# Differential attention and state-space mixer block with normalization and feed-forward

A Trainium2 kernel in Tile, and a series of changes to it. Each change is traced through the code, then its result is given.

The kernel projects the inputs to queries, keys, values and state-space inputs, runs attention and a batched state-space scan with a gated output, and then passes four row blocks through an output projection, a layer norm and a squared-ReLU feed-forward. Most fp32 operands are split into high and low float32r parts, and `mm3` forms each product from three PE matmuls into a PSUM bank. Python generators mix the phases: `interleave` steps one generator at a ratio to another, which fixes the order of instructions in the code, while DRAM scratch tensors carry data between phases. Tile pools with a fixed number of slots per tag hold weights, activations and PSUM sums, and Tile orders reuse of a slot after the last access of its earlier tile.

## The inputs

The reference program's inputs, by name, type and shape:

~~~text
x_prompt: float32 [1, 2048, 1024]
x_sample: float32 [1, 64, 1024]
cache_k: float32 [1, 1, 1024, 8, 64]
cache_v: float32 [1, 1, 1024, 8, 64]
state_ssm_re: float32 [1, 1, 32, 64]
state_ssm_im: float32 [1, 1, 32, 64]
w_in: float32 [1, 1024, 2048]
lambda_q1: float32 [1, 32]
lambda_k1: float32 [1, 32]
lambda_q2: float32 [1, 32]
lambda_k2: float32 [1, 32]
subln_g: float32 [1, 64]
ssm_a_re: float32 [1, 32, 64]
ssm_a_im: float32 [1, 32, 64]
ssm_log_dt: float32 [1, 32]
ssm_b_re: float32 [1, 32, 64, 16]
ssm_b_im: float32 [1, 32, 64, 16]
ssm_c_re: float32 [1, 32, 16, 64]
ssm_c_im: float32 [1, 32, 16, 64]
ssm_d: float32 [1, 32, 16]
w_glu: float32 [1, 512, 1024]
b_glu: float32 [1, 1024]
w_out: float32 [1, 1024, 1024]
ln1_g: float32 [1, 1024]
ln1_b: float32 [1, 1024]
w_up: float32 [1, 1024, 4096]
w_down: float32 [1, 4096, 1024]
ln2_g: float32 [1, 1024]
ln2_b: float32 [1, 1024]
~~~

## The kernel

This version passes the check below. Parts that the changes do not touch are left out, as marked.

~~~python
import math
from itertools import chain
from contextlib import ExitStack
import numpy as np
import concourse.bacc as bacc
import concourse.bass as bass
import concourse.tile as tile
from concourse import mybir
from concourse.bass_utils import run_bass_kernel_spmd
F32 = mybir.dt.float32
F32R = mybir.dt.float32r
I32 = mybir.dt.int32
AF = mybir.ActivationFunctionType
ALU = mybir.AluOpType
AX = mybir.AxisListType
PSUM = bass.MemoryType.PSUM
DRAM = bass.MemoryType.DRAM
D = 1024
SEQ = 2048
DEC = 64
PAST = 1024
NT = SEQ + 2 * DEC
NL = NT // 128
AW = 512
NH = 8
HD = 64
NMAP = 16
G = 32
PS = 64
C = 16
T = 8
JP = SEQ // T
NJ = JP + 1 + DEC // T
DFF = 4096
ALPHA = 2.0 ** 0.25
LAM_INIT = 0.8 - 0.6 * math.exp(0.0)
SM_SCALE = 32.0 ** -0.5
EPS = 1e-5
NEG = -1.0e30
SSM_HG = 8
SSM_LAG = 8
ZB = 1
UB = 2
R0 = 8.0
R1 = 10.0
PSB = 2
GB = 2
RATES = [24, 145, 150, 200]
RC = 0.0
IB = 2
QB = 2
R5 = 130
R6 = 4
R7 = 0.75
LATE = 2
NHS = 2
NHT = 2
# ... lines 58 to 60 left out
CKB = 1
CK0 = 6
U7 = 3
WGB = 2
PARTS = [1, 0, 0, 0]
A0S = 0
U8 = 0
VVB = 2
VB = 2
U5, U6 = 2, 0
HIP = 200000
PU, PD, *APB = 1, 2, 2, 2, 1
MB = 2
EB = 1
EARLY = 1
U1, U2, U4 = 2, 3, 0
LN_E = 'pd'
LN_E2 = 'dp'
LN_E3 = 'pd'
LN_E4 = 'pd'
GF = 3
GO, GO3 = [[int(c) for c in x] for x in '44,332'.split(',')]
HL = 3
HB3 = 3
LG3 = 2
DL_E = 'pp'
HL_E = 'ppd'
EV = 0
HH_E = 'd'
GBF = 2
NH_E = 'd'
RAWB, UPB, DNB, RB, HB = 3, 2, 4, 1, 5
GC = math.sqrt(2.0 / math.pi)
CHUNK_BLOCKS = [(b * 2, 2 if b < 7 else 3) for b in range(8)]
SC = 1024
D1 = 1
KROWS = 99
ABUF = [5, 3, 9, 2, 3]
class K:
    pass
def blk_cols(b):
    t0, n = CHUNK_BLOCKS[b]
    return t0 * 128, min(n * 128, SEQ + DEC - t0 * 128)
def build(nc, tc, io, ctx):
    k = K()
    sync, act, dve, pool, pe = nc.sync, nc.scalar, nc.vector, nc.gpsimd, nc.tensor
    XLO = (pool, dve)
    eng = lambda c: {"p": pool, "d": dve, "a": act}[c]
    LNE, LNE2, LNE3, LNE4 = ([eng(c) for c in e] for e in (LN_E, LN_E2, LN_E3, LN_E4))
    DLO, HLO, NHE, HHE = [eng(c) for c in DL_E], [eng(c) for c in HL_E], eng(NH_E), eng(HH_E)
    def dma(out, in_):
        f = lambda a: a.bitcast(F32) if a.dtype == F32R else a
        sync.dma_start(out=f(out), in_=f(in_))
    def split(dst_hi, dst_lo, src, hi_eng=None, lo_eng=None):
        if (hi_eng or act) is act:
            act.activation(out=dst_hi, in_=src, func=AF.Copy)
        else:
            hi_eng.tensor_copy(out=dst_hi, in_=src)
        (lo_eng or dve).tensor_tensor(out=dst_lo, in0=src, in1=dst_hi.bitcast(F32), op=ALU.subtract)
    def mm3(ps, lh, ll, rh, rl, start, stop):
        pe.matmul(ps, lhsT=lh, rhs=rh, start=start, stop=False)
        pe.matmul(ps, lhsT=lh, rhs=rl, start=False, stop=False)
        pe.matmul(ps, lhsT=ll, rhs=rh, start=False, stop=stop)
    def tt(e, out, a, b, op):
        e.tensor_tensor(out=out, in0=a, in1=b, op=op)
    def rsqrt(sp, out, x, shape, tag):
        u = sp.tile([128] + shape[1:], F32, tag=tag + "u", name="rs_u")[:shape[0]]
        y = sp.tile([128] + shape[1:], F32, tag=tag + "y", name="rs_y")[:shape[0]]
# ... lines 129 to 134 left out
    def exp_exact(sp, out, x, shape, tag):
        n = sp.tile(shape, F32, tag=tag + "n", name="ex_n")
        r = sp.tile(shape, F32, tag=tag + "r", name="ex_r")
        p = sp.tile(shape, F32, tag=tag + "p", name="ex_p")
        ni = sp.tile(shape, I32, tag=tag + "i", name="ex_i")
# ... lines 140 to 154 left out
    def sincos(sp, s_out, c_out, x, shape, tag):
        n = sp.tile(shape, F32, tag=tag + "n", name="sc_n")
        r = sp.tile(shape, F32, tag=tag + "r", name="sc_r")
        r2 = sp.tile(shape, F32, tag=tag + "q", name="sc_q")
        sg = sp.tile(shape, F32, tag=tag + "g", name="sc_g")
        p = sp.tile(shape, F32, tag=tag + "p", name="sc_p")
# ... lines 161 to 185 left out
    dr = ctx.enter_context(tc.tile_pool(name="scr", bufs=1, space=DRAM))
    def scratch(name, shape, dt=F32):
        return dr.tile(shape, dt, name=name)
    QS = scratch("s_q", [AW, 3, NT], F32R)
    KS = scratch("s_k", [AW, 3, SEQ], F32R)
    KC = scratch("s_kc", [AW, 3, PAST + DEC], F32R)
    QPARTS, KPARTS = ((0, 2), (1,)), ((0, 1), (2,))
    VS = scratch("s_v", [NH, 128, NL, 2, HD], F32R)
    VC = scratch("s_vc", [NH, 128, PAST // 128, 2, HD], F32R)
    KMS, QMS = (scratch("s_" + n, [3, 1024], F32R) for n in ("km", "qm"))
    US = scratch("s_u", [AW, T, NJ])
    GY = scratch("s_gy", [AW, T, NJ])
    KP = scratch("s_kp", [C, G, 240])
    OS = scratch("s_o", [NT, AW])
    MS = [scratch("s_mxh", [D, NT], F32R), scratch("s_mxl", [D, NT], F32R)]
    X1 = scratch("s_x1", [NT, D])
    XT = [scratch("s_x1h", [D, NT], F32R), scratch("s_x1l", [D, NT], F32R)]
    cst = ctx.enter_context(tc.tile_pool(name="cst", bufs=1, side="left"))
    ident = cst.tile([128, 128], F32, name="ident")
    dma(out=ident, in_=io["ident"])
    sg08 = cst.tile([128, HD], F32, name="sg08")
    neglam = cst.tile([128, 1], F32, name="neglam")
    def load_w(st, wh, wl, c0, n, eng):
        for kk in range(8):
            for c in range(0, n, 512):
                raw = st.tile([128, 512], F32, tag="wr", name="wr")
                dma(out=raw, in_=io["w_in"][kk * 128:(kk + 1) * 128, c0 + c:c0 + c + 512])
                split(wh[:, kk, c:c + 512], wl[:, kk, c:c + 512], raw, lo_eng=eng)
    def masks(st):
        for i, dst in enumerate((KMS, QMS)):
            m0 = st.tile([3, 512], F32, tag="wr", name="mk0")
            m1 = st.tile([3, 512], F32R, tag="mk1", name="mk1", bufs=1)
            dma(out=m0, in_=io["mask"][i])
            dve.tensor_copy(out=m1, in_=m0)
            for c in range(0, 1024, 512):
                dma(out=dst[:, c:c + 512], in_=m1)
    def load_x(xp, b):
        n = 256 if b < 8 else 128
        h = xp.tile([128, 8, 256], F32R, tag="xh", name="xh")
        l = xp.tile([128, 8, 256], F32R, tag="xl", name="xl")
        for q in range(4):
            raw = xp.tile([128, 2, 256], F32, tag="xr", name="xr")
            dma(out=raw[:, :, :n], in_=io["xT"][q * 256:(q + 1) * 256, b * 256:b * 256 + n].rearrange("(k p) n -> p k n", p=128))
            split(h[:, 2 * q:2 * q + 2, :n], l[:, 2 * q:2 * q + 2, :n], raw[:, :, :n], lo_eng=XLO[(b + q) % len(XLO)])
        return h, l
    def split_v(vv, v):
        split(vv[:, :, 0], vv[:, :, 1], v.rearrange("p (h d) -> p h d", d=HD), hi_eng=dve, lo_eng=pool)
    def proj_uv(wu, wv, xp, x0, c2):
        op = c2.enter_context(tc.tile_pool(name="ouv", bufs=2, side="right"))
        pm = c2.enter_context(tc.tile_pool(name="pmu", bufs=4, space=PSUM, side="right"))
        ut = op.tile([128, 4, T, NJ], F32, name="ut", bufs=1)
        pool.memset(ut[:, :, :, JP:JP + 1], 0.0)
        def rows(x, w, t, nr, name):
            ps = pm.tile([128, 512], F32, tag="pv", name=name)
            s = slice(t * 128, t * 128 + nr)
            for kk in range(8):
                mm3(ps[:nr], x[0][:, kk, s], x[1][:, kk, s], w[0][:, kk], w[1][:, kk], kk == 0, kk == 7)
            r = op.tile([128, 512], F32, tag="v", name="v", bufs=VB)
            act.activation(out=r[:nr], in_=ps[:nr], func=AF.Copy)
            return r
        def u_block(b, x):
            for c in range(4):
                ps = pm.tile([128, 512], F32, tag="pu", name="pu")
# ... lines 249 to 253 left out
        def u_sample(x):
            r = rows(x, wu, 0, DEC, "pus")
            ps = pm.tile([128, 512], F32, tag="pu", name="put").rearrange("p (c n) -> p c n", c=4)[:, :, :DEC]
# ... lines 257 to 262 left out
        def v_block(b, x):
# ... lines 264 to 270 left out
            for q in range(2):
                vv = op.tile([128, 4, 2, 2, HD], F32R, tag="vv", name="vv", bufs=VVB)
# ... lines 273 to 292 left out
    def proj_qk(wq, wk, xp, x0, c2):
        op = c2.enter_context(tc.tile_pool(name="o1", bufs=2, side="right"))
        pm = c2.enter_context(tc.tile_pool(name="pm1", bufs=QB, space=PSUM, side="right"))
        pt = c2.enter_context(tc.tile_pool(name="pt1", bufs=2, space=PSUM, side="right"))
        cs = op.tile([128, 2, NL, 8], F32, name="cs", bufs=1)
        dma(out=cs[:, 0], in_=io["cos8"])
        dma(out=cs[:, 1], in_=io["sin8"])
        def transposes(src, dst, parts, ncol, c0):
            ps = pt.tile([128, 4, 128], F32, tag="pt", name="pt")
            for c in range(4):
                pe.transpose(out=ps[:, c, :], in_=src[:, c * 128:(c + 1) * 128], identity=ident)
            h = op.tile([128, 4, 128], F32R, tag="tph", name="tph")
            l = op.tile([128, 4, 128], F32R, tag="tpl", name="tpl")
# ... lines 306 to 311 left out
        for i in range(NL):
# ... lines 313 to 318 left out
            qk = op.tile([128, 1024], F32, tag="qk", name="qk")
            for cg, (wh, wl) in ((1, wk), (0, wq)):
                ps = pm.tile([128, 512], F32, tag="pm", name="pm")
# ... lines 322 to 325 left out
            ra = op.tile([128, 32, 8], F32, tag="ra", name="ra", bufs=1)
            rb = op.tile([128, 32, 8], F32, tag="rb", name="rb", bufs=1)
# ... lines 328 to 335 left out
            def pend(qk=qk, i=i, r0=r0):
                transposes(qk[:, 0:512], QS, QPARTS, 128, r0)
                if i < 16:
                    transposes(qk[:, 512:1024], KS, KPARTS, 128, r0)
                else:
                    transposes(qk[:, 512:1024], KC, KPARTS, 64, PAST)
# ... lines 342 to 344 left out
    def cache_keys(c2):
        op = c2.enter_context(tc.tile_pool(name="ck", bufs=CKB, side="right"))
        for i in range(PAST // 128):
            raw = op.tile([128, 512], F32, tag="ckr", name="cvr")
            dma(out=raw, in_=io["cv"][i * 128:i * 128 + 128, :])
            for q, t_ in enumerate("hl"):
                vv = op.tile([128, 4, 2, HD], F32R, tag="ck" + t_, name="cvv")
                split_v(vv, raw[:, q * 256:q * 256 + 256])
                dma(out=VC.rearrange("h p i e d -> p i h (e d)")[:, i, q * 4:q * 4 + 4], in_=vv.rearrange("p h e d -> p h (e d)"))
            if i % 2:
                yield
        for c in range(4):
            for hf in range(2):
                h = op.tile([128, 512], F32R, tag="ckh", name="ckh")
                l = op.tile([128, 512], F32R, tag="ckl", name="ckl")
                rr, cc = slice(c * 128, (c + 1) * 128), slice(hf * 512, hf * 512 + 512)
                raw = op.tile([128, 512], F32, tag="ckr", name="ckr")
                dma(out=raw, in_=io["ckT"][rr, cc])
                split(h, l, raw, hi_eng=pool, lo_eng=pool)
                for t_, js in zip((h, l), KPARTS):
                    for j in js:
                        dma(out=KC[rr, j, cc], in_=t_)
                yield
    def lam_setup(sp):
        lq = sp.tile([128, 4, 32], F32, name="lq")
        dma(out=lq, in_=io["lamv"])
        pr = sp.tile([128, 2, 32], F32, name="lpr")
        tt(dve, pr, lq[:, 0:2, :], lq[:, 2:4, :], ALU.mult)
        sm = sp.tile([128, 2], F32, name="lsm")
        dve.tensor_reduce(out=sm, in_=pr, axis=AX.X, op=ALU.add)
        ex = sp.tile([128, 2], F32, name="lex")
# ... lines 376 to 380 left out
    def attn_pools(c2, bufs, pb):
        a = K()
        p = lambda n, b, **kw: c2.enter_context(tc.tile_pool(name="a" + n, bufs=b, side="right", **kw))
# ... lines 384 to 386 left out
        a.fold = p("c", 1).tile([128, HD], F32, name="fold")
        tt(dve, a.fold, ident[:, 0:HD], ident[:, HD:128], ALU.add)
        return a
    def load_maps(a, h, ksrc, nk, q0, nq):
        kt, qt = [], []
        for m in range(2):
            r = slice((2 * h + m) * 32, (2 * h + m) * 32 + 32)
            qt.append(a.qp.tile([KROWS, 512], F32R, tag="q", name="qst"))
# ... lines 395 to 397 left out
            for c0 in range(0, nk, 1024):
                n = min(nk - c0, 1024)
                t = a.kp.tile([KROWS, 1024], F32R, tag="k", name="kst") if n > 64 else a.k2.tile([KROWS, 64], F32R, tag="k%d" % m, name="ks2")
# ... lines 401 to 404 left out
    def aux(a):
        return a.pt.tile([128, 512], F32, tag="t", name="aux")[:, 0:256]
    class Unit:
# ... lines 408 to 423 left out
        def rows(self, k_):
            return min(128, self.nk - k_ * 128)
        def keys(self, m, rows, c0, c1):
            return self.head()[0][m][c0 // 1024][0:rows, c0 % 1024:(c1 - 1) % 1024 + 1]
        def bank(self, t, m, b):
            a, nr = self.a, self.nr
            qst = self.head()[1]
            if m == 0 and b == 0:
                if self.r is None:
                    self.r = a.mp.tile([128, 2, 2], F32, tag="r", name="r")
                self.mx = a.mp.tile([128, 2, 4], F32, tag="mx", name="mx")
                self.ls = a.mp.tile([128, 2, 2], F32, tag="ls", name="ls")
                self.nm = a.mp.tile([128, 2], F32, tag="nm", name="nm")
            c0, c1 = b * 512, min(b * 512 + 512, self.nks[t])
            p, o = c0 // SC, c0 % SC
            if o == 0:
                self.s[t, m, p] = a.fp.tile([128, SC], F32, tag="f", name="s")
            s = self.s[t, m, p]
            ps = a.ps.tile([128, 512], F32, tag="s", name="sps")
# ... lines 443 to 458 left out
        def coef(self, t, n):
            a, nr = self.a, self.nr
            l = self.ls[:nr, :, 0]
            if n > 1:
                l = a.mp.tile([128, 2], F32, tag="l", name="l")[:nr]
# ... lines 464 to 466 left out
            c = a.mp.tile([128, 1], F32, tag="c%d" % t, name="c")
            dve.scalar_tensor_tensor(out=c[:nr], in0=l[:, 0:1], scalar=neglam[:nr], in1=r[:, 1:2], op0=ALU.mult, op1=ALU.mult)
            self.s[t] = c
        def scaled(self, t, p):
            x = self.s[t, 1, p][:self.nr, :min(SC, self.nks[t] - p * SC)]
            act.activation(out=x, in_=x, func=AF.Copy, scale=self.s[t][:self.nr])
        def comb(self, t, b):
            p, o = b * 512 // SC, b * 512 % SC
            x0, x1 = (self.s[t, m, p][:self.nr, o:min(o + 512, self.nks[t] - p * SC)] for m in range(2))
            tt(pool, x0, x0, x1, ALU.add)
        def st(self, g):
# ... lines 478 to 480 left out
            ps = a.pt.tile([128, 512], F32, tag="t", name="tps")
# ... lines 482 to 484 left out
            w = a.wp.tile([128, 2, 512], F32R, tag="w", name="w")
            split(w[:kr, 0, :n], w[:kr, 1, :n], ps[:kr, :n])
            self.w[g] = w
        def pv(self, g):
            vt, nr = self.head()[2], self.nr
            if g == 0:
                self.oT = self.a.po.tile([128, 256], F32, tag="o", name="oT")
# ... lines 492 to 501 left out
        def fin1(self):
            self.osb = self.a.tp.tile([128, 256], F32, tag="osb", name="osb")
            act.activation(out=self.osb[:, :self.nq], in_=self.oT[:, :self.nq], func=AF.Copy)
        def fin2(self):
# ... lines 506 to 509 left out
            o = self.a.tp.tile([128, 2, HD], F32, tag="o", name="o")
# ... lines 511 to 513 left out
        def combs(self, t):
            f = []
            for b in range((self.nks[t] + 511) // 512):
                if b * 512 % SC == 0:
                    f.append(lambda b=b: self.scaled(t, b * 512 // SC))
                f.append(lambda b=b: self.comb(t, b))
            return f
# ... lines 521 to 537 left out
    def head_units(a, h, j0, j1):
        got = []
        def head():
            if not got:
                nk = j1 * 256
                kst, qst = load_maps(a, h, KS, nk, j0 * 256, nk - j0 * 256)
                vt = [a.vp.tile([128, 8, 128], F32R, tag="v", name="vt") for c in range(0, 2 * j1, 8)]
# ... lines 545 to 550 left out
    def sample_unit(a, h):
        got = []
        def head():
            if not got:
                kst, qst = load_maps(a, h, KC, PAST + DEC, SEQ, DEC)
                vt = [a.vp.tile([128, 8, 128], F32R, tag="v", name="vt"), a.k2.tile([128, 1, 128], F32R, tag="v", name="vt2")]
# ... lines 557 to 581 left out
    def ssm_disc(kp, sp):
        NC_ = G // 2
        k.ss = ss = K()
        a = sp.tile([128, 3, NC_], F32, name="adisc")
        dma(out=a, in_=io["adisc"])
        sh = [128, NC_]
        t = lambda nm: (kp if nm in ("fr", "fi", "rho") else sp).tile(sh, F32, name=nm)
# ... lines 589 to 593 left out
        v = sp.tile([128, 2, NC_], F32, name="uv0")
        sincos(sp, v[:, 1], v[:, 0], ang, sh, "ds")
        ss.g = g = kp.tile([128, 2, NC_, 9], F32, name="pg")
# ... lines 597 to 599 left out
        t1 = sp.tile([128, 2, NC_], F32, name="ct1")
# ... lines 601 to 626 left out
        ss.u = kp.tile([128, 2, 8, NC_], F32, name="uu")
        q = sp.tile([128, 2, NC_], F32, name="uq")
        for n in range(10):
            w = ss.u[:, :, n - 2] if n > 1 else sp.tile([128, 2, NC_], F32, name="uv%d" % (n + 1))
# ... lines 631 to 638 left out
        ss.zz = kp.tile([C, 1, 112], F32, name="zz")
        pool.memset(ss.zz, 0.0)
        dma(out=KP[:, :, 0:112], in_=ss.zz.to_broadcast([C, G, 112]))
        ss.dsb = kp.tile([C, G], F32, name="dsb")
        dma(out=ss.dsb, in_=io["dT"])
        ss.fin = kp.tile([128, 2, 2, 16], F32, name="hfin")
    def ssm_pools(c2):
        w = K()
        w.kp = c2.enter_context(tc.tile_pool(name="ssk", bufs=2, side="left"))
        w.bp = c2.enter_context(tc.tile_pool(name="ssb", bufs=1, side="left"))
        w.sp = c2.enter_context(tc.tile_pool(name="sst", bufs=2, side="left"))
        w.pm = c2.enter_context(tc.tile_pool(name="pms", bufs=PSB, space=PSUM, side="left"))
        return w
    def ssm_build(w, bt):
        ss = k.ss
        HG = SSM_HG
        HP = HG // 2
        gs = slice(bt * HG, (bt + 1) * HG)
        qs = slice(bt * HP, (bt + 1) * HP)
        bp, pm = w.bp, w.pm
        m = K()
        m.km = w.kp.tile([128, HG, 128], F32, tag="km", name="km", bufs=MB)
        m.em = w.kp.tile([128, HP, 2, 128], F32, tag="em", name="em", bufs=1)
        m.gf = w.kp.tile([128, 2, HP, 9, C], F32, tag="gf", name="gf", bufs=MB)
        m.et = w.kp.tile([128, 2, HP, NJ], F32, tag="et", name="et", bufs=EB)
        bc = bp.tile([128, 2, 2, HP, C], F32, tag="bc", name="bc")
        dma(out=bc[:, 0], in_=io["bP"][:, :, qs, :])
        dma(out=bc[:, 1], in_=io["cP"][:, :, qs, :])
        s3 = [128, 2, HP, C]
        bb, t1 = (bp.tile(s3, F32, tag=n, name=n) for n in ("bb", "bt1"))
        for o, f, op in ((bb, ss.fr, None), (t1, ss.fi, ALU.subtract)):
            for ri in range(2):
                tt(pool, o[:, ri], bc[:, 0, ri], f[:, qs].unsqueeze(2).to_broadcast([128, HP, C]), ALU.mult)
        tt(pool, bb[:, 0], bb[:, 0], t1[:, 1], ALU.subtract)
        tt(pool, bb[:, 1], bb[:, 1], t1[:, 0], ALU.add)
        yield
        def powers(out, x, n, neg):
            s4 = [128, HP, n, C]
            tmp = bp.tile([128, 2, HP, 9, C], F32, tag="btm", name="btm")[:, :, :, 0:n]
            xs = [x[:, ri].unsqueeze(2).to_broadcast(s4) for ri in range(2)]
            gg = [ss.g[:, ri, qs, 0:n].unsqueeze(3).to_broadcast(s4) for ri in range(2)]
            tt(pool, out[:, 0], xs[0], gg[0], ALU.mult)
            tt(pool, tmp[:, 0], xs[1], gg[1], ALU.mult)
            tt(pool, out[:, 0], out[:, 0], tmp[:, 0], ALU.subtract)
            tt(dve, out[:, 1], xs[0], gg[1], ALU.mult)
            tt(dve, tmp[:, 1], xs[1], gg[0], ALU.mult)
            if neg:
                dve.scalar_tensor_tensor(out=out[:, 1], in0=out[:, 1], scalar=-1.0, in1=tmp[:, 1], op0=ALU.mult, op1=ALU.subtract)
            else:
                tt(dve, out[:, 1], out[:, 1], tmp[:, 1], ALU.add)
        ep = bp.tile([128, HP * NJ], F32, tag="vx", name="ep")[:, 0:2 * HP * T * C].rearrange("p (r q t c) -> p r q t c", r=2, q=HP, t=T)
        powers(ep, bb, T, False)
        for ri in range(2):
            pse = pm.tile([128, HP, 128], F32, tag="pi", name="pse", bufs=IB)
            for q in range(HP):
                pe.transpose(out=pse[:, q, :], in_=ep[:, ri, q].rearrange("p s c -> p (s c)"), identity=ident)
            act.activation(out=m.em[:, :, ri, :], in_=pse, func=AF.Copy)
        powers(m.gf, bc[:, 1], 9, True)
        yield
        k0 = bp.tile([128, HG, 128], F32, tag="btm", name="k0")[0:C]
        dd = bp.tile([C, HG, C], F32, tag="dd", name="dd")
        for e in range(2):
            psk = pm.tile([C, HP, 128], F32, tag="pi", name="psk", bufs=IB)
            o = slice(e * 64, e * 64 + 64)
            for q in range(HP):
                for ri in range(2):
                    pe.matmul(psk[:, q, :], lhsT=bb[o, ri, q, :], rhs=m.gf[o, ri, q, 0:8, :].rearrange("p t c -> p (t c)"),
                              start=ri == 0, stop=ri == 1)
            act.activation(out=k0.rearrange("c (q e) n -> c e q n", e=2)[:, e], in_=psk, func=AF.Copy)
        tt(dve, dd, ss.dsb[:, gs].unsqueeze(2).to_broadcast([C, HG, C]), ident[0:C, 0:C].unsqueeze(1).to_broadcast([C, HG, C]), ALU.mult)
        tt(dve, k0[:, :, 0:C], k0[:, :, 0:C], dd, ALU.add)
        dma(out=KP[:, gs, 112:240], in_=k0)
        for n in range(T):
            dma(out=m.km[n * C:(n + 1) * C, :, :], in_=KP[:, gs, n * C:n * C + 128])
# ... lines 713 to 716 left out
        for l in range(1, 8):
            n = 1 << l
            tmp = bp.tile([128, 2, HP, 128], F32, tag="btm", name="etm")[:, :, :, 0:n]
            us = ss.u[:, 1, l, qs].unsqueeze(2).to_broadcast([128, HP, n])
            for ri in range(2):
                tt(pool, e[:, ri, :, n:2 * n], e[:, ri, :, 0:n], ss.u[:, 0, l, qs].unsqueeze(2).to_broadcast([128, HP, n]), ALU.mult)
                tt(pool, tmp[:, ri], e[:, 1 - ri, :, 0:n], us, ALU.mult)
                tt(pool, e[:, ri, :, n:2 * n], e[:, ri, :, n:2 * n], tmp[:, ri], (ALU.subtract, ALU.add)[ri])
        pool.tensor_copy(out=e[:, :, :, JP:NJ], in_=e[:, :, :, 0:NJ - JP])
        w.mats = m
        yield
    def ssm_run(w, m, bt):
        ss = k.ss
        HG = SSM_HG
        HP = HG // 2
# ... lines 732 to 734 left out
        ug = bp.tile([128, HG, NJ], F32, tag="ug", name="ug", bufs=UB)
        for s in range(T):
            dma(out=ug[(7 - s) * C:(8 - s) * C, :, :], in_=US.rearrange("(g c) s j -> s c g j", c=C)[s, :, gs, :])
        z = bp.tile([128, 2, HP, NJ], F32, tag="z", name="z", bufs=ZB)
        vt = bp.tile([128, 2, HP, NJ + 1], F32, tag="vt", name="vt")
        v = vt[:, :, :, 1:NJ + 1]
        vx = bp.tile([128, HP, NJ], F32, tag="vx", name="vx")
        h0 = bp.tile([128, 2, HP], F32, tag="h0", name="h0", bufs=2)
        dma(out=h0, in_=io["h0"][:, :, qs])
        pool.memset(vt[:, :, :, 0], 0.0)
        for q in range(HP):
            for ri in range(2):
                psi = pm.tile([128, 512], F32, tag="pi", name="psi", bufs=IB)
# ... lines 748 to 757 left out
        def turn(out, x, ops):
            tt(dve, out, x, m.et[:, 0:1].to_broadcast([128, 2, HP, NJ]), ALU.mult)
            for ri in range(2):
                tt(dve, vx, x[:, 1 - ri], m.et[:, 1], ALU.mult)
                tt(dve, out[:, ri], out[:, ri], vx, ops[ri])
# ... lines 763 to 773 left out
        for g in range(HG):
            psy = pm.tile([128, 512], F32, tag="ps", name="psy")
# ... lines 776 to 780 left out
            gy = sp.tile([128, NJ], F32, tag="gy", name="gy", bufs=GB)
# ... lines 782 to 803 left out
    def glu(c2):
        wp = c2.enter_context(tc.tile_pool(name="wg", bufs=1, side="left"))
        st = c2.enter_context(tc.tile_pool(name="stg", bufs=2, side="left"))
        pm = c2.enter_context(tc.tile_pool(name="pmg", bufs=2, space=PSUM, side="left"))
        wh = wp.tile([128, 4, 1024], F32R, name="whg")
        wl = wp.tile([128, 4, 1024], F32R, name="wlg")
        gy = wp.tile([128, 4, T, NJ], F32, name="gyg")
        with level(U7):
            for kk in range(4):
                raw = st.tile([128, 1024], F32, tag="wr", name="wrg", bufs=WGB)
# ... lines 814 to 818 left out
        bg = wp.tile([128, 8], F32, name="bg")
        hb = wp.tile([128, 8], F32, name="hb")
        dma(out=bg, in_=io["bglu"])
        dve.tensor_scalar(out=hb, in0=bg, scalar1=0.5, scalar2=None, op0=ALU.mult)
        for b in range(8):
# ... lines 824 to 826 left out
            gh = st.tile([128, 4, 320], F32R, tag="gh", name="gh")
            gl = st.tile([128, 4, 320], F32R, tag="gl", name="gl")
# ... lines 829 to 837 left out
            for zt in range(4):
                za = pm.tile([128, 512], F32, tag="za", name="za", bufs=1)
                zb = pm.tile([128, 512], F32, tag="zb", name="zb", bufs=1)
# ... lines 841 to 844 left out
                h = st.tile([128, 320], F32R, tag="sh", name="sh")
                l = st.tile([128, 320], F32R, tag="sl", name="sl")
                th = st.tile([128, 320], F32, tag="tg", name="tg")
# ... lines 848 to 854 left out
    def block_pools(c2, w):
        p = lambda n, b, **kw: (w.top if n in "xh" else c2).enter_context(tc.tile_pool(name="b" + n, bufs=b, side="left", **kw))
        w.top = ExitStack()
        w.raw, w.up, w.dn, w.r, w.sm = p("raw", RAWB), p("up", UPB), p("dn", DNB), p("r", RB), p("sm", 2)
        w.acc, w.g = p("acc", 2), p("g", GBF)
        w.x, w.h = p("x", 1), p("h", HB)
        w.ps = dict(pu=[p("pu", PU, space=PSUM)], pd=[p("pd", PD, space=PSUM)])
    def psum(w, name):
        pools = w.ps[name]
        pools.append(pools.pop(0))
        return pools[-1].tile([128, 512], F32, tag=name, name=name)
    def load_raw(w, src, p=None):
        raw = (p or w.raw).tile([128, 512], F32, tag="raw", name="raw")
        dma(out=raw if len(src.shape) == 2 else raw.rearrange("p (k n) -> p k n", n=128), in_=src)
        return raw
    def up_w(w, f):
        r = []
        for q in range(2):
            wh = w.up.tile([128, 4, 128], F32R, tag="wh", name="fwh")
            wl = w.up.tile([128, 4, 128], F32R, tag="wl", name="fwl")
# ... lines 875 to 878 left out
    def down_w(w, src, c, p=None):
        raw = load_raw(w, src[:, c * 512:c * 512 + 512])
        d = tuple((p or w.dn).tile([128, 512], F32R, tag="d" + m, name="d" + m) for m in "hl")
        split(*d, raw, lo_eng=DLO[c])
        return d
# ... lines 884 to 898 left out
    def layer_norm(w, b, which, tiles, eng, after):
# ... lines 900 to 902 left out
        mv = sp.tile([128, 4, 2], F32, tag="lnmv", name="lnmv")[:, :n]
        ve, rs, nm = (sp.tile([128, 4], F32, tag="ln" + t, name="ln" + t)[:nr, :n] for t in "vrn")
        for i, r in enumerate(rows):
            st = sp.tile([128, 2, 6], F32, tag="lnst", name="lnst")[:nr]
# ... lines 907 to 924 left out
    def load_gb(b, which, p):
        b.gb[which] = [p.tile([128, D], F32, name=which + m) for m in "gb"]
        for x, m in zip(b.gb[which], ("_g", "_b")):
            dma(out=x, in_=io[which + m].to_broadcast([128, D]))
    def transposed(w, src, h, l):
        nr = src.shape[0]
        ps = psum(w, "pu").rearrange("p (c n) -> p c n", n=128)[:, :, :nr]
        for c in range(4):
            pe.transpose(out=ps[:, c, :], in_=src[:, c * 128:(c + 1) * 128], identity=ident[:nr, :nr])
        split(h, l, ps)
    def norm_heads(a, tiles):
        got = []
        for i in tiles:
            nr = 128 if i < 16 else 64
            x = a.fp.tile([128, 1024], F32, tag="f", name="nh")
            ot, sq = (x[:nr, c:c + 512].rearrange("p (h d) -> p h d", d=HD) for c in (0, 512))
            dma(out=ot, in_=OS[i * 128:i * 128 + nr, :].rearrange("p (h d) -> p h d", d=HD))
            ms = a.mp.tile([128, NH], F32, tag="ms", name="ms")[:nr]
            rs = a.mp.tile([128, NH], F32, tag="rs", name="rs")[:nr]
# ... lines 944 to 952 left out
        for i, nr, x in got:
            ps = a.pt.tile([128, 4, 128], F32, tag="t", name="nps")[:, :, :nr]
# ... lines 955 to 957 left out
            split(h, l, ps)
            for t_, d_ in ((h, MS[0]), (l, MS[1])):
                dma(out=d_[0:AW, i * 128:i * 128 + nr].rearrange("(c p) n -> p c n", p=128), in_=t_)
        yield
    def load_rows(b):
        b.acc = [(w.acc if t < 4 else b.pacc).tile([128, D], F32, tag="acc%d" % t, name="acc") for t in range(b.nt)]
        for t in range(b.nt):
            nr = min(128, b.n - t * 128)
            dma(out=b.acc[t][:nr, :], in_=io["xn"][b.c0 + t * 128:b.c0 + t * 128 + nr, :])
    def load_mix(b, tiles, qs=(1, 0)):
        if tiles[0] == 0 and 1 in qs:
            b.xh, b.xl = (b.px.tile([128, 8, b.n], F32R, tag="x" + m, name="bx" + m) for m in "hl")
        c0, c1 = tiles[0] * 128, min(tiles[-1] * 128 + 128, b.n)
        for q in qs:
            for part, x in ((0, b.xh), (1, b.xl)):
                dma(out=x[:, q * 4:q * 4 + 4, c0:c1], in_=MS[part].rearrange("(c p) n -> p c n", p=128)[:, q * 4:q * 4 + 4, b.c0 + c0:b.c0 + c1])
    def groups(tiles, n):
        full = [t for t in tiles if t < 4]
        return [full[i:i + n] for i in range(0, len(full), n)] + [[t] for t in tiles if t == 4]
    def block_out(w, b, rest):
        def x1t(t, c, r):
            transposed(w, r, *[x[:, c * 4:c * 4 + 4, t * 128:t * 128 + r.shape[0]] for x in (b.xh, b.xl)])
        wo = lambda kk, c: down_w(w, io["w_out"][kk * 128:(kk + 1) * 128, :], c)
        kks = [4, 5, 6, 7, 0, 1, 2, 3]
        for part in b.parts:
            early = b.early and not b.loaded
            if early:
                load_mix(b, part, (1,))
            got = b.loaded
            i = 0
            for n in b.go:
                if not got and (i + n > 4 or not early):
                    while state.done * 128 < b.c0 + part[-1] * 128:
                        yield "wait"
                    load_mix(b, part, (0,) if early else (1, 0))
                    got = True
                ks = kks[i:i + n]
                lhs = [(b.xh[:, kk], b.xl[:, kk]) for kk in ks]
                for c in range(2):
                    with level(U2):
                        d = {c: [wo(kk, c) for kk in ks]}
                    if i + n < 8 or c == 0:
                        yield from urgent(down(w, b, lhs, d, i == 0, part), U2)
                        continue
                    for tiles in groups(part, b.lg1):
                        yield from urgent(down(w, b, lhs, d, i == 0, tiles), U2)
                        with level(U2):
                            layer_norm(w, b, "ln1", tiles, b.eng1, x1t)
                        yield
                i += n
        yield from rest()
    def block_ffn(w, b, mid=None, end=None):
        n = b.n
        hts, d = [], []
        NF = DFF // 128
        held = NF - b.hold
        wd = lambda f, c, p=None: down_w(w, io["w_down"][f * 128:(f + 1) * 128, :], c, p)
        first = True
        for f in range(NF):
            wu = up_w(w, f)
            if f < held:
                d.append(wd(f, 0))
            elif f == held and b.dd is not w.dn:
                rd = {c: [wd(i, c, b.dd) for i in range(held, NF)] for c in range(2)}
            hh, hl = ((b.h if f < held else b.hh).tile([128, n], F32R, tag="h" + m, name="h" + m) for m in "hl")
            cuts = [0, 256, n] if n > 512 or f < NF0 else [0, n]
            for c0, c1 in zip(cuts, cuts[1:]):
                cs = slice(c0, c1)
                cw = c1 - c0
                ps = psum(w, "pu")
                for kk in range(8):
                    mm3(ps[:, :cw], *[x[:, kk % 4] for x in wu[kk // 4]], b.xh[:, kk, cs], b.xl[:, kk, cs], kk == 0, kk == 7)
                r = w.r.tile([128, 512], F32, tag="r", name="fr")
                act.activation(out=r[:, :cw], in_=ps[:, :cw], func=AF.Relu)
                act.activation(out=r[:, :cw], in_=r[:, :cw], func=AF.Square)
                split(hh[:, cs], hl[:, cs], r[:, :cw], hi_eng=HHE, lo_eng=HLO[f % len(HLO)])
                yield
            if mid and f == NF - 8:
                mid()
            hts.append((hh, hl))
            if f == NF - 1 and end:
                end()
            if f < held and (len(hts) == GF or f == held - 1):
                d1 = [wd(f - len(hts) + 1 + i, 1) for i in range(len(hts))]
                yield from down(w, b, hts, {0: d}, first, range(b.nt))
                yield from down(w, b, hts, {1: d1}, first, range(b.nt))
                hts, d, first = [], [], False
        def rest():
            d = rd if b.dd is not w.dn else {c: [wd(f, c) for f in range(held, NF)] for c in range(2)}
            for tiles in groups(range(b.nt), b.lg):
                yield from down(w, b, hts, d, False, tiles)
                layer_norm(w, b, "ln2", tiles, b.eng2, lambda t, c, r: dma(
                    out=io["y_o"][b.c0 + t * 128:b.c0 + t * 128 + r.shape[0], c * 512:c * 512 + 512], in_=r))
                yield
        return rest
    def level(n):
        return tc.high_priority(n * 100000) if n else ExitStack()
    def urgent(g, n):
        while True:
            with level(n):
                if next(g, g) is g:
                    return
            yield
    def run(g):
        for _ in g:
            pass
    def interleave(main, fill, ratio):
        acc = 0.0
        done = False
        for r in main:
            acc += ratio or r
            while acc >= 1.0 and not done:
                acc -= 1.0
                x = next(fill, fill)
                done = x is fill
                if x == "wait":
                    acc = 0.0
        return done
    with ExitStack() as c1:
        cssp = ExitStack()
        ssp = cssp.enter_context(tc.tile_pool(name="ssc", bufs=1, side="left"))
        wp = c1.enter_context(tc.tile_pool(name="wuqk", bufs=1, side="right"))
        xp = c1.enter_context(tc.tile_pool(name="xin", bufs=2, side="right"))
        def slot(p, t):
            return [p.tile([128, 8, 512], F32R, tag=t + m, name="w" + m) for m in "hl"]
        def fill1():
            with ExitStack() as c2:
                yield from ssm_all(c2)
            dma(out=io["h_o"], in_=k.ss.fin)
            cssp.close()
            if not GS1:
                yield from fill2()
        def fill2():
            with ExitStack() as c2:
                yield from glu(c2)
        fl = fill1()
        with ExitStack() as c2:
            wvp = c2.enter_context(tc.tile_pool(name="wv", bufs=1, side="right"))
            st = c2.enter_context(tc.tile_pool(name="st1", bufs=2, side="right"))
# ... lines 1097 to 1099 left out
            with ExitStack() as c3:
                stp = c3.enter_context(tc.tile_pool(name="sst0", bufs=1, side="left"))
# ... lines 1102 to 1114 left out
        with ExitStack() as c2:
            ck = cache_keys(c2)
            for i, _ in enumerate(urgent(proj_qk(wq, wk, xp, x0, c2), U6)):
# ... lines 1118 to 1120 left out
                if i >= CK0:
                    next(ck, None)
            run(ck)
        if GS1:
            run(fl)
            fl = fill2()
    w = K()
    state = K()
    state.done, state.cur = 0, -1
    B = [K() for _ in range(4)]
    for i, b in enumerate(B):
        b.c0, b.n, b.nt = i * 512, (512, 576)[i == 3], (4, 5)[i == 3]
    def heads(a):
        for tiles in state.sets:
            for t in range(0, len(tiles), NHT):
                for i, _ in enumerate(norm_heads(a, tiles[t:t + NHT])):
                    if i == 1:
                        state.done = tiles[t:t + NHT][-1] + 1
                    yield
    def blocks():
        yield from urgent(fl, U4)
        block_pools(cw, w)
        for i, b in enumerate(B):
            b.px, b.h, b.hh, b.dd, b.loaded, b.early = w.x, w.h, w.h, w.dn, False, EARLY and i == 0
            b.eng1, b.eng2, b.lg, b.hold, b.gb, b.lg1, b.go = LNE, LNE2, LG2, 2, {}, LG, GO
            b.parts = [range(0, 2), range(2, b.nt)] if PARTS[i] else [range(b.nt)]
        ready = lambda b: state.done >= (b.c0 + 127 + b.n) // 128
        def load(b):
            if ready(b):
                b.loaded = True
                load_mix(b, range(b.nt))
        load_rows(B[0])
        none = lambda: iter(())
        rest = none
        for i in range(3):
            b = B[i]
            if i and not b.loaded:
                yield from rest()
                rest = none
                while not ready(b):
                    yield "wait"
                load(b)
            state.cur = i
            yield from block_out(w, b, rest)
            if i < 2:
                rest = yield from block_ffn(w, b, lambda: load_rows(B[i + 1]), lambda: load(B[i + 1]))
            else:
                state.rest = yield from block_ffn(w, b)
    def attention_all(a):
        sets = [(0, 1, False), (1, 2, False), (2, 4, False), (4, 6, True), (6, 8, False)] if A0S else [(0, 2, False), (2, 4, False), (4, 6, True), (6, 8, False)]
        units, ends, rates = [], [], []
        rts = RATES if not A0S else [RATES[0] / 2, RATES[0] / 2] + RATES[1:]
        for (j0, j1, smp), steps in zip(sets, rts):
            us = [x for h in range(NH) for x in head_units(a, h, j0, j1) + ([sample_unit(a, h)] if smp else [])]
            cost = [u.nkt * u.nt + RC for u in us]
            units += us
            rates += [steps * c / sum(cost) for c in cost]
            ends.append(len(units))
        tiles = state.sets = [range(2 * j0, 2 * j1 + (j1 == 8)) for j0, j1, _ in sets]
        hd = heads(a)
        done = 0
        at = [e + LATE for e, t in zip(ends, tiles) for _ in range((len(t) + NHT - 1) // NHT * 2)]
        for i, _ in enumerate(attention(units)):
            for _ in range(NHS):
                if done < len(at) and i >= at[done]:
                    done += 1
                    with ExitStack() as hp:
                        hp.enter_context(tc.high_priority(HIP))
                        next(hd)
            yield rates[min(i, len(rates) - 1)]
        return hd
    cw = ExitStack()
    with cw:
        f2 = blocks()
        with ExitStack() as ca:
            a = attn_pools(ca, ABUF, APB)
            hd = [None]
            def main():
                hd[0] = yield from attention_all(a)
            interleave(main(), f2, None)
            for _ in hd[0]:
                next(f2, None)
            for _ in range(R5):
                next(f2, None)
        with ExitStack() as c2:
            p = lambda n, b, **kw: c2.enter_context(tc.tile_pool(name="o" + n, bufs=b, side="right", **kw))
            b = B[3]
            while state.cur < 2:
                next(f2)
            b.px, b.pacc, b.h = p("x", 1), p("acc", 1), p("h", HB3)
            w.ps["pu"].append(p("pu", 2, space=PSUM))
            w.ps["pd"].append(p("pd", 3, space=PSUM))
            for _ in range(R6):
                next(f2, None)
            load_rows(b)
            load_mix(b, range(b.nt))
            b.loaded = True
            b.eng1, b.eng2, b.lg1, b.go = LNE3, LNE4, LG3, GO3
            load_gb(b, "ln1", p("g", 1))
            def rest():
                yield from f2
                yield from state.rest()
            interleave(block_out(w, b, rest), f2, R7)
            w.top.close()
            with ExitStack() as c3:
                b.hold, b.lg = HL, 1
                b.hh, b.dd = (c3.enter_context(tc.tile_pool(name="t" + n, bufs=i, side="left")) for n, i in (("h", HL), ("d", 2 * HL)))
                load_gb(b, "ln2", c3.enter_context(tc.tile_pool(name="tg", bufs=1, side="left")))
                def last():
                    r = yield from block_ffn(w, b)
                    yield from r()
                run(last())
_POS = np.concatenate([np.arange(SEQ).reshape(16, 16, 8).transpose(0, 2, 1).reshape(-1)])
_SPOS = np.arange(DEC).reshape(8, 8).T.reshape(-1)
def _consts():
    inv = (np.float32(500000.0) ** (-np.arange(0, 8, 2, dtype=np.float32) / np.float32(8))).astype(np.float32)
    pos = np.concatenate([_POS, PAST + _SPOS, PAST + _SPOS]).astype(np.float32)
    ang = (pos[:, None] * inv[None, :]).astype(np.float32)
    cos, sin = np.cos(ang.astype(np.float64)).astype(np.float32), np.sin(ang.astype(np.float64)).astype(np.float32)
    cos8 = np.concatenate([cos, cos], 1).reshape(NL, 128, 8).transpose(1, 0, 2)
    sin8 = np.concatenate([-sin, sin], 1).reshape(NL, 128, 8).transpose(1, 0, 2)
    ch = (_POS % 256) // 64
    ch = ch[:512]
    km = np.stack([(ch == r).astype(np.float32) for r in (1, 2, 3)])
    qm = np.stack([np.where(ch < r, np.float32(NEG), np.float32(0)) for r in (1, 2, 3)]).astype(np.float32)
    mask = np.stack([km, qm])
    return dict(cos8=cos8, sin8=sin8, mask=mask, ident=np.eye(128, dtype=np.float32))
_OUT = dict(y_o=(SEQ + DEC, D), k_o=(SEQ + DEC, AW), v_o=(SEQ + DEC, AW), h_o=(128, 2, 2, 16))
def kernel(**inp):
# ... lines 1250 to 1255 left out
    def pair(v):
        return v.reshape(16, 2, PS).transpose(1, 2, 0).reshape(128, 16)
# ... lines 1258 to 1270 left out
    io = {n[3:]: nc.dram_tensor(n, v.shape, mybir.dt.from_np(v.dtype), kind="ExternalInput").ap() for n, v in arrays.items()}
    for n, s in _OUT.items():
        io[n] = nc.dram_tensor("out_" + n, s, F32, kind="ExternalOutput").ap()
# ... lines 1274 to 1279 left out
    def un(a, w):
        return a[:SEQ][ip].reshape((1, SEQ) + w), a[SEQ:][isp].reshape((1, DEC) + w)
# ... lines 1282 to 1288 left out
~~~

## The check

Each version is built for the chip and then run in the instruction-level simulator with its race detector on. The run must end, and the outputs must be finite and agree with the reference within bounds. A version can fail by a data race (a PSUM bank conflict among them), a semaphore race, a deadlock, NaN or inf, wrong values, a read of memory that it has not written, or a refusal by the build. The simulator fills memory that was never written with NaN and refuses most reads of bytes that still belong to an earlier tile. Tile gives a tile its slot at its first write; tiles of one tag take their slots in the order in which the code first writes them, while other ready work may be reordered; a deadlock over slots is found when the kernel is built.

## Change 1, to the kernel above

~~~diff
--- before.py
+++ after.py
@@ -686,7 +686,7 @@
                 dve.scalar_tensor_tensor(out=out[:, 1], in0=out[:, 1], scalar=-1.0, in1=tmp[:, 1], op0=ALU.mult, op1=ALU.subtract)
             else:
                 tt(dve, out[:, 1], out[:, 1], tmp[:, 1], ALU.add)
-        ep = bp.tile([128, HP * NJ], F32, tag="vx", name="ep")[:, 0:2 * HP * T * C].rearrange("p (r q t c) -> p r q t c", r=2, q=HP, t=T)
+        ep = bp.tile([128, 2, HP, T, C], F32, tag="ep", name="ep")
         powers(ep, bb, T, False)
         for ri in range(2):
             pse = pm.tile([128, HP, 128], F32, tag="pi", name="pse", bufs=IB)
@@ -697,14 +697,14 @@
         yield
         k0 = bp.tile([128, HG, 128], F32, tag="btm", name="k0")[0:C]
         dd = bp.tile([C, HG, C], F32, tag="dd", name="dd")
-        for e in range(2):
-            psk = pm.tile([C, HP, 128], F32, tag="pi", name="psk", bufs=IB)
-            o = slice(e * 64, e * 64 + 64)
-            for q in range(HP):
+        for q in range(HG // 4):
+            psk = pm.tile([C, 4, 128], F32, tag="pi", name="psk", bufs=IB)
+            for g in range(4):
+                o, p = g % 2 * 64, q * 2 + g // 2
                 for ri in range(2):
-                    pe.matmul(psk[:, q, :], lhsT=bb[o, ri, q, :], rhs=m.gf[o, ri, q, 0:8, :].rearrange("p t c -> p (t c)"),
+                    pe.matmul(psk[:, g, :], lhsT=bb[o:o + 64, ri, p, :], rhs=m.gf[o:o + 64, ri, p, 0:8, :].rearrange("p t c -> p (t c)"),
                               start=ri == 0, stop=ri == 1)
-            act.activation(out=k0.rearrange("c (q e) n -> c e q n", e=2)[:, e], in_=psk, func=AF.Copy)
+            act.activation(out=k0[:, q * 4:(q + 1) * 4, :], in_=psk, func=AF.Copy)
         tt(dve, dd, ss.dsb[:, gs].unsqueeze(2).to_broadcast([C, HG, C]), ident[0:C, 0:C].unsqueeze(1).to_broadcast([C, HG, C]), ALU.mult)
         tt(dve, k0[:, :, 0:C], k0[:, :, 0:C], dd, ALU.add)
         dma(out=KP[:, gs, 112:240], in_=k0)
~~~

The change moves `ep` out of the `vx` tag into its own tag and fills each `psk` bank with four consecutive groups, alternating partitions 0–63 and 64–127 of `bb` and `m.gf`. Two things are to be checked: whether pool `ssb` with tag `ep` fits in SBUF beside the pools open with it, and whether matmuls from both partition halves never write one `psk` bank at the same time.

`ep` holds 2 × 4 × 8 × 16 fp32 values, 4096 bytes per partition, in one slot of `ssb`, while tag `vx` keeps 4 × 265 × 4 = 4240 bytes for `ssm_run`. The pool grows by 4096 bytes; that bears on room and leaves the order of the PE instructions in the code as it was.

A `psk` of `[C, 4, 128]` fp32 is 2048 bytes on partitions 0–15: one whole bank, one quadrant. For g = 0, `o, p = g % 2 * 64, q * 2 + g // 2` gives o = 0, and both matmuls read `bb` and `m.gf` at partitions 0–63. For g = 1, o = 64: the very next PE instruction reads partitions 64–127 and writes `psk[:, 1, :]`, the same bank and quadrant.

No wait falls between them: both are PE instructions in program order, and the one reader, `act.activation`, follows all eight matmuls. The Trainium skill's TensorE page says that matmuls on distinct row groups run concurrently, and its PSUM page that two row tiles of one tiling mode writing one bank and quadrant collide. The disjoint columns 0–127 and 128–255 do not help, so these two writes race.

Verdict: it fails with a data race.

Result: the version failed with a data race.

~~~text
PsumBankConflict: PSUM bank conflict (core 0): PE WRITE(psk_2313) and the earlier PE WRITE(psk_2313) both use PSUM bank 0, partitions 0-31, and nothing orders them: the earlier instruction is PE instruction #1323 and engine PE is only synchronized with PE instructions through #1304. PSUM collision: two Tensor Engine matmuls from different row tiles (stationary operands at SBUF partitions 0 and 64, tiling mode 64x32) write the same PSUM bank quadrant (partitions 0-15 and 0-15) without ordering. The PE array runs different row tiles of one tiling mode concurrently; on trn2 this is NRT error 1004 (PSUM_COLLISION) at 4 or more fp32 columns per matmul and silently wrong sums at 1-2 columns. Order the two with a semaphore wait, or put them on different banks. (neuron-cc's scheduler fences such pairs, in a pass concourse does not run; Tile serializes the accesses to each PSUM bank.)
[cut]
~~~

## Change 2, to the kernel above

~~~diff
--- before.py
+++ after.py
@@ -51,7 +51,8 @@
 QB = 2
 R5 = 130
 R6 = 4
-R7 = 0.75
+R7 = 1.0
+R8 = 0.4
 LATE = 2
 NHS = 2
 NHT = 2
@@ -977,7 +978,7 @@
     def block_out(w, b, rest):
         def x1t(t, c, r):
             transposed(w, r, *[x[:, c * 4:c * 4 + 4, t * 128:t * 128 + r.shape[0]] for x in (b.xh, b.xl)])
-        wo = lambda kk, c: down_w(w, io["w_out"][kk * 128:(kk + 1) * 128, :], c)
+        wo = lambda kk, c: down_w(w, io["w_out"][kk * 128:(kk + 1) * 128, :], c, b.wo)
         kks = [4, 5, 6, 7, 0, 1, 2, 3]
         for part in b.parts:
             early = b.early and not b.loaded
@@ -1141,7 +1142,7 @@
         yield from urgent(fl, U4)
         block_pools(cw, w)
         for i, b in enumerate(B):
-            b.px, b.h, b.hh, b.dd, b.loaded, b.early = w.x, w.h, w.h, w.dn, False, EARLY and i == 0
+            b.wo, b.px, b.h, b.hh, b.dd, b.loaded, b.early = w.dn, w.x, w.h, w.h, w.dn, False, EARLY and i == 0
             b.eng1, b.eng2, b.lg, b.hold, b.gb, b.lg1, b.go = LNE, LNE2, LG2, 2, {}, LG, GO
             b.parts = [range(0, 2), range(2, b.nt)] if PARTS[i] else [range(b.nt)]
         ready = lambda b: state.done >= (b.c0 + 127 + b.n) // 128
@@ -1152,7 +1153,7 @@
         load_rows(B[0])
         none = lambda: iter(())
         rest = none
-        for i in range(3):
+        for i in range(2):
             b = B[i]
             if i and not b.loaded:
                 yield from rest()
@@ -1162,10 +1163,8 @@
                 load(b)
             state.cur = i
             yield from block_out(w, b, rest)
-            if i < 2:
-                rest = yield from block_ffn(w, b, lambda: load_rows(B[i + 1]), lambda: load(B[i + 1]))
-            else:
-                state.rest = yield from block_ffn(w, b)
+            rest = yield from block_ffn(w, b, *((lambda: load_rows(B[1]), lambda: load(B[1])) if i == 0 else ()))
+        yield from rest()
     def attention_all(a):
         sets = [(0, 1, False), (1, 2, False), (2, 4, False), (4, 6, True), (6, 8, False)] if A0S else [(0, 2, False), (2, 4, False), (4, 6, True), (6, 8, False)]
         units, ends, rates = [], [], []
@@ -1200,36 +1199,49 @@
             interleave(main(), f2, None)
             for _ in hd[0]:
                 next(f2, None)
-            for _ in range(R5):
-                next(f2, None)
+        cps = cw.enter_context(ExitStack())
+        for t, n in (("pu", 2), ("pd", 3)):
+            w.ps[t].append(cps.enter_context(tc.tile_pool(name="o" + t, bufs=n, side="right", space=PSUM)))
         with ExitStack() as c2:
             p = lambda n, b, **kw: c2.enter_context(tc.tile_pool(name="o" + n, bufs=b, side="right", **kw))
-            b = B[3]
-            while state.cur < 2:
-                next(f2)
+            b, l = B[3], B[2]
             b.px, b.pacc, b.h = p("x", 1), p("acc", 1), p("h", HB3)
-            w.ps["pu"].append(p("pu", 2, space=PSUM))
-            w.ps["pd"].append(p("pd", 3, space=PSUM))
-            for _ in range(R6):
-                next(f2, None)
+            b.hh = b.h
+            b.wo = l.wo = b.dd = p("wo", 4)
             load_rows(b)
             load_mix(b, range(b.nt))
             b.loaded = True
-            b.eng1, b.eng2, b.lg1, b.go = LNE3, LNE4, LG3, GO3
+            b.eng1, b.lg1, b.go = LNE3, LG3, GO3
             load_gb(b, "ln1", p("g", 1))
-            def rest():
-                yield from f2
-                yield from state.rest()
-            interleave(block_out(w, b, rest), f2, R7)
-            w.top.close()
-            with ExitStack() as c3:
-                b.hold, b.lg = HL, 1
-                b.hh, b.dd = (c3.enter_context(tc.tile_pool(name="t" + n, bufs=i, side="left")) for n, i in (("h", HL), ("d", 2 * HL)))
-                load_gb(b, "ln2", c3.enter_context(tc.tile_pool(name="tg", bufs=1, side="left")))
-                def last():
-                    r = yield from block_ffn(w, b)
-                    yield from r()
-                run(last())
+            interleave(block_out(w, b, lambda: iter(())), f2, R7)
+            run(f2)
+            f3 = block_ffn(w, b)
+            def third():
+                load_rows(l)
+                load_mix(l, range(l.nt))
+                l.loaded = True
+                l.eng1, l.eng2, l.lg1, l.gb["ln1"] = LNE3, LNE4, LG3, b.gb["ln1"]
+                yield from block_out(w, l, lambda: iter(()))
+                yield "out"
+            got = []
+            def main():
+                got.append((yield from f3))
+            t = third()
+            interleave(main(), t, R8)
+            run(t)
+            l.hold, l.lg = HL, 1
+            got2 = []
+            def last():
+                got2.append((yield from block_ffn(w, l)))
+            f4 = last()
+            interleave(got[0](), f4, 1.0)
+        with ExitStack() as c3:
+            p = lambda n, b: c3.enter_context(tc.tile_pool(name="t" + n, bufs=b, side="right"))
+            l.hh, l.dd = p("h", HL), p("d", 2 * HL)
+            load_gb(l, "ln2", p("g", 1))
+            run(f4)
+            run(got2[0]())
+        w.top.close()
 _POS = np.concatenate([np.arange(SEQ).reshape(16, 16, 8).transpose(0, 2, 1).reshape(-1)])
 _SPOS = np.arange(DEC).reshape(8, 8).T.reshape(-1)
 def _consts():
~~~

The change runs block 3 before block 2, interleaves their phases, and adds a four-slot `wo` pool for `block_out` weights and block 3's held down weights. Two things are to be checked: whether `third()` has taken its last `wo` tiles before `f3` fills those slots with `rd`, and whether `l.hh` and `l.dd` are set before `f4` reaches `f == held`.

`third()` runs `block_out` on `l` with `l.go` = [4, 4]: four `wo` weights, then a `down`, four times over, the last `down` split in two groups. Its last `wo` request follows three downs over four row tiles, 12 row tiles. Before f = 30, where `rd` is made, `f3` yields 2 × 30 = 60 times at its cuts (n = 576) and passes 10 × 2 downs over five row tiles, 100 in all. At `R8` = 0.4 that pays for 24 steps plus 40 row tiles. All of `third()`, 16 row tiles and three further yields, therefore precedes `rd`, whose 2 × 2 tiles per tag fill the four slots and wait only on earlier downs. Until then `third()` takes its weights from `wo` and `f3` its down weights from `w.dn`, so neither waits for a weight slot on the other's downs.

For `l`, `HL` = 3 gives `held` = 29. `got[0]()` covers five row tiles in two columns, in at most five groups with one further yield each. Before f = 29, `f4` has at least 29 yields and 20 downs over four row tiles, 80 in all, so one step per yield leaves it far short. `l.hh` and `l.dd` are assigned before `run(f4)`, with 3 and 6 slots for f = 29 to 31.

Verdict: it passes the check.

Result: the version passed the check.

## Change 3, on top of change 2

~~~diff
--- before.py
+++ after.py
@@ -978,7 +978,7 @@
     def block_out(w, b, rest):
         def x1t(t, c, r):
             transposed(w, r, *[x[:, c * 4:c * 4 + 4, t * 128:t * 128 + r.shape[0]] for x in (b.xh, b.xl)])
-        wo = lambda kk, c: down_w(w, io["w_out"][kk * 128:(kk + 1) * 128, :], c, b.wo)
+        wo = lambda kk, c: down_w(w, io["w_out"][kk * 128:(kk + 1) * 128, :], c)
         kks = [4, 5, 6, 7, 0, 1, 2, 3]
         for part in b.parts:
             early = b.early and not b.loaded
~~~

The change makes `block_out` take its `w_out` weights from `w.dn` instead of `b.wo`, leaving the `wo` pool to `b.dd`. Two things are to be checked: whether the four `w.dn` slots per tag can serve `third()` and `f3` in their interleaved first-write order, and whether they can serve block 3's `block_out` and `f2` in theirs.

`f3` runs block 3, n = 576, so `cuts` gives two yields per f, and each f below `held` takes `wd(f, 0)` from `w.dn` before them. `interleave(main(), t, R8)` adds up 0.4, 0.8, 1.2: `third()` makes its first step after three yields, when `f3` holds the `dh` tiles of f = 0 and f = 1. With `l.go` = [4, 4] that step asks for kk = 4 to 7 from the same `DNB` = 4 slots. kk = 4 and 5 take the last two, and kk = 6 waits.

`f3` frees its two only through the `down` at `len(hts) == GF`, which needs `wd(2, 0)`, a `dh` written in code order after kk = 6 and 7. `third()` frees its two only through a `down` that needs kk = 6 and 7. Partial reads free nothing: every row tile must read a weight before its slot is free, and each unfinished sum keeps one of 2 + 3 `pd` slots. `third()` opens its first sums before the `down` of `f3` begins, which leaves fewer than the five that `f3` needs, and at 0.4 steps per yield sums of `f3` take the rest before `third()` opens its fourth.

Block 3's `block_out` and `run(f2)` stand before `f3`; even with all their tiles released, seven tiles meet four slots and the circle closes.

Verdict: it deadlocks.

Result: the version deadlocked.

~~~text
DeadlockException: Deadlock detected!
Tile raw_29254 (needed by I-29255, InstDMACopy from kernel.py::114) is waiting for a slot of tag 'raw' (without tag= or offset=, a tile's tag is its name) of pool 'bg' (bufs=2); all of that tag's slots are held by raw_29247, raw_29249.
Tile dh_24999 (needed by I-25001, InstActivation from kernel.py::117) is waiting for a slot of tag 'dh' (without tag= or offset=, a tile's tag is its name) of pool 'bdn' (bufs=4); all of that tag's slots are held by dh_24855, dh_24935, dh_24987, dh_24993.
Tile pd_25187 (needed by I-25188, InstMatmult from kernel.py::122) is waiting for a slot of tag 'pd' (without tag= or offset=, a tile's tag is its name) of pool 'bpd' (bufs=2); all of that tag's slots are held by pd_25009, pd_25165.
[cut]
~~~
